# A change to a kernel

A Trainium2 kernel in raw Bass for eight cores. Each change is traced through the code before it is run; then its result is given, and at the end why.

## The inputs

From the reference program:

~~~python
D_MODEL = 1024
BATCH = 8
SEQ = 2048
DEPTH = 1
DEC_BATCH = 128
DEC_SEQ = 4
PAST_LEN = 16384
PAGE_SIZE = 128
N_META = 16
POOL_WIDTH = D_MODEL // 2
POOL_WINDOWS = (2, 4, 8, 16)
POOL_GROUPS = len(POOL_WINDOWS)
POOL_GROUP_DIM = POOL_WIDTH // POOL_GROUPS
POOL_BUF = max(POOL_WINDOWS) - 1
GLA_HEADS = 4
GLA_WIDTH = D_MODEL // 2
GLA_DV = GLA_WIDTH // GLA_HEADS
GLA_DK = GLA_DV // 2
GLA_KW = GLA_HEADS * GLA_DK
GLA_GATE_RANK = 16
GLA_TAU = 16.0
GLA_CHUNK = 64
D_FF = -(-8 * D_MODEL // (3 * 256)) * 256
EPS = 1e-6
_IN_SIZES = (POOL_WIDTH, GLA_KW, GLA_KW, GLA_WIDTH, GLA_WIDTH, GLA_GATE_RANK, D_MODEL, D_MODEL)
IN_DIM = sum(_IN_SIZES)
IN_SPLIT_IDX = tuple(int(s) for s in np.cumsum(_IN_SIZES)[:-1])
kernel_name = 'hybrid_pool_gla_gated_decoder_step'
def setup_inputs(seed: int = 0) -> dict:
    key = jax.random.key(seed)
    ks = jax.random.split(key, 20)
    f32 = jnp.float32
    nrm = lambda k, s, sc: jax.random.normal(k, s, f32) * sc
    return {
        'x_prompt': nrm(ks[0], (BATCH, SEQ, D_MODEL), 1.0),
        'x_sample': nrm(ks[1], (DEC_BATCH, DEC_SEQ, D_MODEL), 1.0),
        'state_pool': nrm(ks[2], (DEPTH, DEC_BATCH, POOL_BUF, POOL_WIDTH), 1.0),
        'state_gla': nrm(ks[3], (DEPTH, DEC_BATCH, GLA_HEADS, GLA_DK, GLA_DV), 1.0),
        'meta_tokens': nrm(ks[4], (N_META, D_MODEL), 1.0),
        'g_mix': 1.0 + nrm(ks[5], (DEPTH, D_MODEL), 0.05),
        'w_in': nrm(ks[6], (DEPTH, D_MODEL, IN_DIM), D_MODEL ** -0.5),
        'w_gk_up': nrm(ks[7], (DEPTH, GLA_GATE_RANK, GLA_KW), GLA_GATE_RANK ** -0.5),
        'b_gk': nrm(ks[8], (DEPTH, GLA_KW), 0.01),
        'w_pool_group': nrm(ks[9], (DEPTH, POOL_GROUPS, POOL_GROUP_DIM, POOL_GROUP_DIM), POOL_GROUP_DIM ** -0.5),
        'pool_scale': 1.0 + nrm(ks[10], (DEPTH, POOL_WIDTH), 0.1),
        'w_pool_proj': nrm(ks[11], (DEPTH, POOL_WIDTH, D_MODEL), POOL_WIDTH ** -0.5),
        'g_gla_norm': 1.0 + nrm(ks[12], (DEPTH, GLA_DV), 0.05),
        'w_gla_proj': nrm(ks[13], (DEPTH, GLA_WIDTH, D_MODEL), GLA_WIDTH ** -0.5),
        'w_out': nrm(ks[14], (DEPTH, D_MODEL, D_MODEL), D_MODEL ** -0.5),
        'g_ffn': 1.0 + nrm(ks[15], (DEPTH, D_MODEL), 0.05),
        'w_ffn_in': nrm(ks[16], (DEPTH, D_MODEL, 2 * D_FF), D_MODEL ** -0.5),
        'w_ffn_out': nrm(ks[17], (DEPTH, D_FF, D_MODEL), D_FF ** -0.5),
        'g_final': 1.0 + nrm(ks[18], (D_MODEL,), 0.05),
    }
~~~

## The kernel

This version passes the check below. Parts that the changes do not touch are left out, as marked.

~~~python
import numpy as np
from contextlib import ExitStack
import concourse.bass as bass
import concourse.mybir as mybir
from concourse.bass_utils import run_bass_kernel_spmd
F32 = mybir.dt.float32
BF16 = mybir.dt.bfloat16
AF = mybir.ActivationFunctionType
ALU = mybir.AluOpType
AX = mybir.AxisListType
SZ = {F32: 4, BF16: 2}
D = 1024
NH = 4
DK = 64
DV = 128
DFF = 2816
EPS = 1e-6
SR = 80
NS = 64
PT = 1024
MC = PT + SR
SC = PT
FF_GROUPS = [(0, 6), (6, 8), (14, 8)]
C_ID = 0
C_MA = 128
C_MAS = 256
C_SEG = 336
C_D0 = 354
C_D0S = 866
C_RC = 946
NCS = 1010
# ... lines 32 to 54 left out
class Trk:
    GR = 32
# ... lines 57 to 70 left out
    def _sem(self, name):
        if name not in self.sems:
            self.sems[name] = self.es.enter_context(self.nc.semaphore(name))
            self.tot[name] = 0
        return self.sems[name]
# ... lines 76 to 103 left out
    def _all(self, xs):
        out = []
        for x in xs:
            out.extend(self._keys(x))
        return out
    def _deps(self, reads, writes):
        deps = {}
        def add(s, v):
            if deps.get(s, 0) < v:
                deps[s] = v
# ... lines 114 to 124 left out
    def _wait(self, e, deps, skip=()):
        for s, v in deps.items():
            if s in skip:
                continue
            if self.waited[e].get(s, 0) < v:
                self.eng[e].wait_ge(self.sems[s], v)
                self.waited[e][s] = v
    def _commit(self, ev, reads, writes):
        s, v = ev
        for k in reads:
            r = self.readers.setdefault(k, {})
            if r.get(s, 0) < v:
                r[s] = v
        for k in writes:
            self.lastw[k] = ev
            self.readers[k] = {}
    def op(self, e, fns, reads=(), writes=()):
        if callable(fns):
            fns = [fns]
        reads = self._all(reads)
        writes = self._all(writes)
        deps = self._deps(reads, writes)
        own = 'E_' + e
        self._wait(e, deps, skip=(own,) if e == 'pe' else ())
        ins = None
        for f in fns:
            ins = f(self.eng[e])
        self.tot[own] += 1
        ins.then_inc(self.sems[own], 1)
        self._commit((own, self.tot[own]), reads, writes)
    def dma(self, q, sem, pairs, reads=(), writes=(), **kw):
        self._sem(sem)
        reads = self._all(reads)
        writes = self._all(writes)
        deps = self._deps(reads, writes)
        if self.tot[sem] > 0 and deps.get(sem, 0) < self.tot[sem]:
            deps[sem] = self.tot[sem]
        self._wait(q, deps)
        for (out, in_) in pairs:
            ins = self.eng[q].dma_start(out=out, in_=in_, **kw)
            self.tot[sem] += 16
            ins.then_inc(self.sems[sem], 16)
        self._commit((sem, self.tot[sem]), reads, writes)
    def wait_all(self, e, semnames):
        for s in semnames:
            if self.tot.get(s, 0) > 0 and self.waited[e].get(s, 0) < self.tot[s]:
                self.eng[e].wait_ge(self.sems[s], self.tot[s])
                self.waited[e][s] = self.tot[s]
def build_program():
    nc = bass.Bass("TRN2", target_bir_lowering=False)
    es = ExitStack()
    def din(name, shape):
        return nc.dram_tensor(name, list(shape), F32, kind="ExternalInput").ap()
    def dout(name, shape):
        return nc.dram_tensor(name, list(shape), F32, kind="ExternalOutput").ap()
    xp = din("xp", [2048, D]); xm = din("xm", [SR, D])
    hist = din("hist", [128, 2, 608]); sgla = din("sgla", [128, 16, 2, 128])
    g_mix = din("g_mix", [1, D]); g_ffn = din("g_ffn", [1, D]); g_fin = din("g_final", [1, D])
    g_gn = din("g_gla_norm", [1, 128]); w_gk = din("w_gk", [128, 128]); b_gk = din("b_gk", [128, 2])
    w_pg = din("w_pool_group", [128, 512]); pscale = din("pool_scale", [128, 4])
    w_z = din("w_z", [128, 256])
# ... lines 186 to 188 left out
    cst = din("consts", [128, NCS])
# ... lines 190 to 192 left out
    def sb(name, shape, dt=F32):
        return es.enter_context(nc.sbuf_tensor(name, list(shape), dt))
# ... lines 195 to 200 left out
    qeZ = sb("qeZ", [128, 4, MC], BF16)
    NRING = 4
    ring = [sb(f"ring{i}", [128, 4096], BF16) for i in range(NRING)]
    wz = sb("wz", [128, 256], BF16)
    cs = sb("cs", [128, NCS])
    ident_b = sb("ident_b", [128, 128], BF16)
    gmix_bc = sb("gmix_bc", [128, D]); gffn_bc = sb("gffn_bc", [128, D]); gfin_bc = sb("gfin_bc", [128, D])
    gn_bc = sb("gn_bc", [128, 128])
    pscale_c = sb("pscale_c", [128, 4])
    wpg_b = sb("wpg_b", [128, 512], BF16)
    wgk_s = sb("wgk_s", [128, 128])
    bgk = sb("bgk", [128, 4])
# ... lines 213 to 224 left out
    zrT = sb("zrT", [128, 512])
    sqb = sb("sqb", [128, 512])
    kdm = [sb(f"kdm{i}", [128, 2, 256], BF16) for i in range(2)]
    def f32v(r, off, n):
        return r[:, off // 2:off // 2 + 2 * n].bitcast(F32)
    def bfv(r, off, n):
        return r[:, off // 2:off // 2 + n]
# ... lines 232 to 234 left out
    wtmp = [f32v(R1, i * 2176, 544) for i in range(2)]
    cumb = [f32v(R1, 12672, 1024), f32v(R2, 12288, 1024)]
    Eb = f32v(R2, 0, 4 * 1055).rearrange("p (g n) -> p g n", g=4)
    merged = bfv(R2, 0, 8 * MC).rearrange("p (a n) -> p a n", a=8)
    NX = 3
# ... lines 240 to 248 left out
    hb0 = [bfv(R3, 9216 + k * 2048, 1024) for k in range(4)]
# ... lines 250 to 254 left out
    NB = 8
    banks = [es.enter_context(nc.psum_tensor(f"ps{i}", [128, 512], F32)) for i in range(NB)]
    banks_b = [b[:].bitcast(BF16) for b in banks]
    T = Trk(nc, es)
    T.whole = {f"ps{i}" for i in range(NB)}
    T.split = {"qeZ", "Sf"}
    st = {'rot': list(range(NB)), 'i': 0, 'sg': 0, 'sb': 0, 'tr': 0}
    def nbank():
        st['i'] = (st['i'] + 1) % len(st['rot'])
        return st['rot'][st['i']]
    def nsgt():
        st['sg'] ^= 1
        return sgt[st['sg']]
    def bcast(ap, n):
        return ap.unsqueeze(len(ap.shape)).to_broadcast(list(ap.shape) + [n])
    def pe(fns, reads, writes):
        T.op('pe', fns, reads=reads, writes=writes)
    def act(out, in_, func, scale=1.0, bias=0.0, accum=None):
        rd = [in_] + [x for x in (scale, bias) if not isinstance(x, float)]
        wr = [out] + ([accum] if accum is not None else [])
        if accum is None:
            T.op('act', lambda e: e.activation(out=out, in_=in_, func=func, scale=scale, bias=bias), reads=rd, writes=wr)
        else:
            T.op('act', lambda e: e.activation(out=out, in_=in_, func=func, scale=scale, bias=bias, accum_out=accum),
                 reads=rd, writes=wr)
    def tt(out, a, b, op, eng='dve'):
        T.op(eng, lambda e: e.tensor_tensor(out=out, in0=a, in1=b, op=op), reads=[a, b], writes=[out])
    def stt(out, a, s, b, op0, op1):
        rd = [a, b] + ([] if isinstance(s, float) else [s])
        T.op('dve', lambda e: e.scalar_tensor_tensor(out=out, in0=a, scalar=s, in1=b, op0=op0, op1=op1), reads=rd, writes=[out])
    def cpy(out, in_):
        T.op('dve', lambda e: e.tensor_copy(out=out, in_=in_), reads=[in_], writes=[out])
    def mset(out, v):
        T.op('dve', lambda e: e.memset(out, v), writes=[out])
    def rpow(col, n, r):
        a, b, c = col[0:r, 0:n], col[0:r, n:2 * n], col[0:r, 0:n]
        if n == 1:
            b, c = col[0:r, 1:2], col[0:r, 2:3]
        T.op('pool', lambda e: e.tensor_scalar(out=b, in0=a, scalar1=EPS, scalar2=None, op0=ALU.add), reads=[a], writes=[b])
        tt(c, b, negh[0:r, 0:n], ALU.pow, eng='pool')
        return c
    slabs = []
# ... lines 297 to 300 left out
    sl = {'issued': 0, 'done': [False] * len(slabs), 'next': 0, 'limit': 1}
    def slab_topup():
        while sl['issued'] < min(len(slabs), sl['limit']):
            j = sl['issued']
            if j - NRING >= 0 and not sl['done'][j - NRING]:
                break
            i = j % NRING
            kind, x = slabs[j]
            if kind == 'a':
                dst, src = ring[i][:, :], w_a[x]
            elif kind == 'f':
                dst, src = ring[i][:, :], w_f[x]
            elif kind == 'g':
                dst, src = ring[i][:, 0:3072], w_f2[x]
            else:
                dst, src = ring[i][:, :], sgla.rearrange("p s c v -> p (s c v)")
            T.dma('pool', f'd_ring{i}', [(dst, src)], writes=[dst])
            sl['issued'] += 1
    def next_slab(kind, x):
        slab_topup()
        j = sl['next']; sl['next'] += 1
        assert slabs[j] == (kind, x), (slabs[j], kind, x)
        assert j < sl['issued']
        return j, ring[j % NRING]
    def slab_release(j):
        sl['done'][j] = True
        slab_topup()
    def w8(r):
        return r[:, :].rearrange("p (k n) -> p k n", k=8)
    BLK = {'S': (SC, SR), 'A': (0, 512), 'B': (512, 512), 'X': (0, 368), 'Y': (368, 368), 'Z': (736, 368)}
    UN = {'A': [0, 1, 2, 3], 'B': [4, 5, 6, 7], 'S': ['S']}
    def ucol(u):
        return (SC, SR, 8) if u == 'S' else (u * 128, 128, u)
    def load_x(p, u, q='sp'):
        if u == 'S':
            T.dma(q, 'd_x8', [(xres[0:SR, 8, :], xm[:, :])], writes=[xres[0:SR, 8, :]])
        else:
            t0 = p * PT + u * 128
            T.dma(q, f'd_{q}{u}', [(xres[:, u, :], xp[t0:t0 + 128, :])], writes=[xres[:, u, :]])
    def nstat(xt, jk, r, us):
        col = stat[:, us * 8:us * 8 + 8]
        act(jk[0:r, :], xt, AF.Square, scale=1.0 / 32.0, accum=col[0:r, 0:1])
        return rpow(col, 1, r)
    def napply(xt, hb, g_bc, r, us):
        stt(hb[0:r, :], xt, stat[0:r, us * 8 + 2:us * 8 + 3], g_bc[0:r, :], ALU.mult, ALU.mult)
    def norm_a(xt, hb, g_bc, r, us):
        nstat(xt, hb, r, us)
        napply(xt, hb, g_bc, r, us)
    def norm_b(hb, u):
        c0, r, us = ucol(u)
        b = nbank()
        bb = banks_b[b]
        pe([(lambda e, c=c: e.transpose(out=bb[:, c * 128:c * 128 + r], in_=hb[0:r, c * 128:(c + 1) * 128],
                                        identity=ident_b[0:r, 0:r])) for c in range(8)],
           [hb[0:r, :], ident_b[:, :]], [bb])
        act(hT[:, :, c0:c0 + r], bb.rearrange("p (c n) -> p c n", c=8)[:, :, 0:r], AF.Copy)
    def xpose(out, in_):
        st['tr'] = (st['tr'] + 1) % 4
        T.dma('sp', f"d_tr{st['tr']}", [(out, in_)], reads=[in_], writes=[out], transpose=True)
    def norm_t(hb, u):
        c0, r, us = ucol(u)
        xpose(hT[:, :, c0:c0 + r], hb[0:r, :])
    def mmK(b, rows, n, lw, rx, K):
        out = banks[b][0:rows, 0:n]
        return [(lambda e, k=k: e.matmul(out, lhsT=lw(k), rhs=rx(k), start=(k == 0), stop=(k == K - 1))) for k in range(K)]
    def fm(rg, wk, blk, src=None, K=8):
        c0, n = BLK[blk]
        src = hT if src is None else src
        b = nbank()
        pe(mmK(b, 128, n, wk, lambda k: src[:, k, c0:c0 + n], K), [rg, src[:, 0:K, c0:c0 + n]], [banks[b][:, :]])
        return banks[b][:, 0:n]
    def tm(rg, rk, u, src=None, K=8, n=512):
        c0, r, us = ucol(u)
        src = hT if src is None else src
        b = nbank()
        pe(mmK(b, r, n, lambda k: src[:, k, c0:c0 + r], rk, K), [rg, src[:, 0:K, c0:c0 + r]], [banks[b][:, :]])
        return banks[b][0:r, 0:n]
    def more_slab():
        sl['limit'] += 1
        slab_topup()
    mset(negh[:, :], -0.5)
    act(stat[0:1, 7:8], negh[0:1, 0:1], AF.Square)
    T.dma('act', 'd_id', [(cs[:, 0:128], cst[:, 0:128])], writes=[cs[:, 0:128]])
    load_x(0, 'S', 'pool')
    T.dma('pool', 'd_gm', [(gmix_bc[:, :], g_mix.partition_broadcast(128))], writes=[gmix_bc[:, :]])
    load_x(0, 0, 'pool')
    slab_topup()
    for u in range(1, 6):
        load_x(0, u, 'pool')
    more_slab()
    for u in range(6, 8):
        load_x(0, u, 'pool')
    T.dma('pool', 'd_cs', [(cs[:, 128:NCS], cst[:, 128:NCS])], writes=[cs[:, 128:NCS]])
    T.dma('act', 'd_wgk', [(wgk_s[:, :], w_gk[:, :])], writes=[wgk_s[:, :]])
    T.dma('act', 'd_bgk', [(bgk[:, 0:2], b_gk[:, :])], writes=[bgk[:, 0:2]])
    T.dma('act', 'd_ps', [(pscale_c[:, :], pscale[:, :])], writes=[pscale_c[:, :]])
    T.dma('act', 'd_gn', [(gn_bc[:, :], g_gn.partition_broadcast(128))], writes=[gn_bc[:, :]])
    T.dma('pool', 'd_wz', [(wz[:, :], w_z[:, :])], writes=[wz[:, :]])
    more_slab()
    T.dma('pool', 'd_hi', [(gfin_bc[:, 0:608], hist[:, 0, :]), (gffn_bc[:, 0:608], hist[:, 1, :])],
          writes=[gfin_bc[:, 0:608], gffn_bc[:, 0:608]])
    T.dma('pool', 'd_wpg', [(wpg_b[:, :], w_pg[:, :])], writes=[wpg_b[:, :]])
    more_slab()
    cpy(ident_b[:, :], cs[:, C_ID:C_ID + 128])
    mset(Sf[:, :, :], 0.0)
    T.op('dve', lambda e: e.tensor_scalar(out=bgk[:, 2:4], in0=bgk[:, 0:2], scalar1=-1.0, scalar2=None, op0=ALU.mult),
         reads=[bgk[:, 0:2]], writes=[bgk[:, 2:4]])
    mset(qeZ[:, :, :], 0.0)
    mset(Eb[:, :, 0:15], 0.0)
    done = set()
    def merge(dense, side, t0, t1):
        steps = list(side)
        nst = len(steps)
        acc, k = 0.0, 0
        for cost in dense:
            acc += cost
            want = max(0, min(nst, int(nst * (acc - t0) / (t1 - t0))))
            while k < want:
                steps[k]()
                k += 1
        while k < nst:
            steps[k]()
            k += 1
    final_sems = []
    for p in range(2):
        has_s = (p == 0)
        blks = (['S'] if has_s else []) + ['A', 'B']
        units = (['S'] if has_s else []) + list(range(8))
        done.clear()
        def n1s(i):
            c0, r, us = ucol(units[i])
            nstat(xres[0:r, us, :], hb0[i % 4], r, us)
        def n1a(i):
            c0, r, us = ucol(units[i])
            napply(xres[0:r, us, :], hb0[i % 4], gmix_bc, r, us)
        def prep_bufs(blk):
            n = BLK[blk][1]
            bufs = {'S': prepS, 'A': prepA, 'B': prepB}[blk]
            return [x.rearrange("p (c n) -> p c n", c=2) for x in bufs]
        wzv = wz[:, :].rearrange("p (k n) -> p k n", k=8)
        def prep(blk, ci=0, pp=p):
            c0, n = BLK[blk]
            eT, eiT = prep_bufs(blk)
            cum = cumb[ci][:, 0:2 * n].rearrange("p (c n) -> p c n", c=2)
            d0 = cs[:, C_D0S:C_D0S + SR] if blk == 'S' else cs[:, C_D0:C_D0 + 512]
            def zproj():
                b = nbank()
                fns = []
                for kk in range(4):
                    for g in range(4):
                        k = kk + 4 * (g % 2)
                        fns.append(lambda e, k=k, g=g, kk=kk: e.matmul(banks[b][32 * g:32 * g + 32, 0:n], lhsT=wzv[:, k, :],
                                                                      rhs=hT[:, k, c0:c0 + n], start=(kk == 0), stop=(kk == 3)))
                pe(fns, [wz[:, :], hT[:, :, c0:c0 + n]], [banks[b][:, :]])
                cpy(zrT[:, 0:n], banks[b][:, 0:n])
            def gk():
                outs, fns = [], []
                for c in range(2):
                    out = banks[nbank()][:, 0:n]
                    fns.append(lambda e, c=c, out=out: e.matmul(out, lhsT=wgk_s[64 * c:64 * c + 64, :], rhs=zrT[64 * c:64 * c + 64, 0:n],
                                                                start=True, stop=True))
                    outs.append((out, nsgt()[:, 0:n]))
                pe(fns, [wgk_s[:, :], zrT[:, 0:n]], [o for o, _ in outs])
                for c, (out, sg) in enumerate(outs):
                    act(sg, out, AF.Exp, scale=-1.0, bias=bgk[:, 2 + c:3 + c])
                for out, sg in outs:
                    act(sg, sg, AF.Ln, bias=1.0)
                for c, (out, sg) in enumerate(outs):
                    cc = cum[:, c, :]
                    T.op('dve', lambda e, cc=cc, sg=sg: e.tensor_tensor_scan(out=cc, data0=d0, data1=sg, initial=0.0,
                                                                              op0=ALU.mult, op1=ALU.add),
                         reads=[d0, sg], writes=[cc])
            def exps():
                act(eT, cum, AF.Exp, scale=-1.0 / 16.0)
                act(eiT, cum, AF.Exp, scale=1.0 / 16.0)
            def decs():
                if blk == 'S':
                    cpy(decS[:, :, 0:16], eT[:, :, 3:NS:4])
                    cpy(decS[:, :, 16:17], eT[:, :, SR - 1:SR])
                else:
                    k0 = 0 if blk == 'A' else 4
                    cpy(dec[pp][:, :, k0:k0 + 4], eT[:, :, 127:512:128])
            return [zproj, gk, exps, decs]
        def qk(rg, blk):
            c0, n = BLK[blk]
            eT, eiT = prep_bufs(blk)
            w = w8(rg)
            for j in range(4):
                ps = fm(rg[:, :], lambda k: w[:, k, j * 128:(j + 1) * 128], blk)
                c = j % 2
                if j < 2:
                    for e_ in range(2):
                        pr = slice(e_ * 64, e_ * 64 + 64)
                        stt(qeZ[pr, 2 * c + e_, c0:c0 + n], ps[pr, :], DK ** -0.5, eT[pr, c, :], ALU.mult, ALU.mult)
                else:
                    tt(keT[:, c, c0:c0 + n], ps, eiT[:, c, :], ALU.mult)
                    if blk != 'S':
                        u0 = c0 // 128
                        xpose(keTM[:, u0:u0 + 4, c * 128:(c + 1) * 128], keT[:, c, c0:c0 + 512])
                yield 1.73 * n / 512
        def vproj(rg, u):
            c0, r, us = ucol(u)
            w = w8(rg)
            ps = tm(rg[:, :], lambda k: w[:, k, :], u)
            if p == 0:
                cpy(vTM[0:r, us, :], ps)
            else:
                act(vTM[0:r, us, :], ps, AF.Copy)
        def ogproj(rg, u):
            c0, r, us = ucol(u)
            w = w8(rg)
            ps = tm(rg[:, :], lambda k: w[:, k, :], u)
            sg = nsgt()[0:r, 0:512]
            act(sg, ps, AF.Silu)
            g4 = gn_bc[0:r, :].unsqueeze(1).to_broadcast([r, 4, 128])
            tt(G2[0:r, us, :].rearrange("p (h v) -> p h v", h=4), sg.rearrange("p (h v) -> p h v", h=4), g4, ALU.mult)
        def wsums(E, n, g):
            ln = n - 1
            a = wtmp[0][:, 0:ln]
            tt(a, E[:, 1:n], E[:, 0:ln], ALU.add)
            bi, sh = 0, 2
            for lv in range(g):
                ln -= sh
                tt(wtmp[1 - bi][:, 0:ln], wtmp[bi][:, sh:sh + ln], wtmp[bi][:, 0:ln], ALU.add)
                bi = 1 - bi
                sh *= 2
            return wtmp[bi][:, 0:ln]
        def windows(blk, g):
            w = 2 << g
            m = 16 if (blk == 'A' and p == 0) else 0
            e0 = 16 - m if blk == 'A' else 528
            n = 15 + m + 512
            E = Eb[:, g, e0:e0 + n]
            ws = wsums(E, n, g)
            o = 16 - w
            c0 = BLK[blk][0]
            stt(pooled[:, g, c0:c0 + 512], ws[:, o + m:o + m + 512], 1.0 / w, E[:, 15 + m:527 + m], ALU.mult, ALU.subtract)
            if m:
                mt = ws[:, o:o + 16]
                tt(mt, mt, cs[:, C_RC + 16 * g:C_RC + 16 * g + 16], ALU.mult)
                tt(pooled[:, g, SC + NS:SC + SR], mt, E[:, 15:31], ALU.subtract)
        def swindows(g):
            w = 2 << g
            lo, ln = 16 - w, w + 2
            ta = [x[:, 0:288].rearrange("p (s t) -> p s t", s=16) for x in wtmp]
            E = xe[g]
            tt(ta[0][:, :, 0:ln], E[:, :, lo + 1:lo + 1 + ln], E[:, :, lo:lo + ln], ALU.add)
            bi, sh = 0, 2
            for lv in range(g):
                ln -= sh
                tt(ta[1 - bi][:, :, 0:ln], ta[bi][:, :, sh:sh + ln], ta[bi][:, :, 0:ln], ALU.add)
                bi = 1 - bi
                sh *= 2
            assert ln == 4
            stt(pooled[:, g, SC:SC + NS].rearrange("p (s t) -> p s t", s=16), ta[bi][:, :, 0:4], 1.0 / w, E[:, :, 15:19],
                ALU.mult, ALU.subtract)
            if g == 3:
                T.dma('sp', 'd_gf', [(gffn_bc[:, :], g_ffn.partition_broadcast(128)), (gfin_bc[:, :], g_fin.partition_broadcast(128))],
                      writes=[gffn_bc[:, :], gfin_bc[:, :]])
        def pool_mix(blk, g):
            c0, n = BLK[blk]
            b = nbank()
            out = banks[b][:, 0:n]
            pl = pooled[:, g, c0:c0 + n]
            pe([lambda e: e.matmul(out, lhsT=wpg_b[:, g * 128:(g + 1) * 128], rhs=pl, start=True, stop=True)],
               [wpg_b[:, :], pl], [out])
            act(pl, out, AF.Copy, scale=pscale_c[:, g:g + 1])
        def uproj(rg, blk, g):
            w = w8(rg)
            ps = fm(rg[:, :], lambda k: w[:, k, g * 128:(g + 1) * 128], blk)
            if blk == 'S':
                act(Eb[:, g, 15:31], ps[:, NS:SR], AF.Copy)
                act(xe[g][:, :, 15:19], ps[:, 0:NS].rearrange("p (s t) -> p s t", s=16), AF.Copy)
                return
            e0 = 31 if blk == 'A' else 543
            if p > 0 and blk == 'A':
                act(Eb[:, g, 16:31], Ehist[:, g, :], AF.Copy)
            act(Eb[:, g, e0:e0 + 512], ps, AF.Copy)
            if blk == 'B':
                act(Ehist[:, g, :], Eb[:, g, 1040:1055], AF.Copy)
        gpend = []
        def gflush():
            while gpend:
                gpend.pop(0)()
        def gate(kind, half, rg, wg, blist):
            w = w8(rg)
            w4 = wg[:, :].rearrange("p (k n) -> p k n", k=4)
            for blk in blist:
                c0, n = BLK[blk]
                for j in range(4):
                    oc = half * 4 + j
                    ps = fm(rg[:, :], lambda k: w[:, k, j * 128:(j + 1) * 128], blk)
                    sg = nsgt()[:, 0:n]
                    act(sg, ps, AF.Tanh, scale=0.5)
                    gflush()
                    yield 1.73 * n / 512
                    py = fm(wg[:, :], lambda k: w4[:, k, oc * 128:(oc + 1) * 128], blk, src=(pooled if kind == 'a' else ofT), K=4)
                    mg = merged[:, oc, c0:c0 + n]
                    def fin(sg=sg, py=py, mg=mg):
                        if kind == 'a':
                            stt(mg, sg, 1.0, py, ALU.add, ALU.mult)
                        else:
                            stt(sg, sg, 1.0, py, ALU.add, ALU.mult)
                            tt(mg, mg, sg, ALU.add)
                    gpend.append(fin)
                    yield 0.87 * n / 512
        GB = [6, 7]
        ssb = {}
        def gla(u, i):
# ... lines 610 to 612 left out
            am = attm[bi]
            kt = keS if isS else keTM[:, u, :]
            ob = ofb[bi]
            gcol = gst[:, bi * 8:bi * 8 + 8]
            bo = banks[GB[bi]]
            hold = {}
            def sA1():
                b = nbank()
                ps = banks[b]
                psv = ps[0:r, :].rearrange("p (h n) -> p h n", h=4)
                pe([(lambda e, c=c: e.matmul(psv[:, 2 * c:2 * c + 2, 0:r], lhsT=keT[:, c, c0:c0 + r],
                                             rhs=qeZ[:, 2 * c:2 * c + 2, c0:c0 + r], start=True, stop=True)) for c in range(2)],
                   [keT[:, :, c0:c0 + r], qeZ[:, :, c0:c0 + r]], [ps[:, :]])
                mk = cs[0:r, C_MAS:C_MAS + SR] if isS else cs[0:r, C_MA:C_MA + 128]
                tt(am[0:r, :, 0:r], psv[:, :, 0:r], mk.unsqueeze(1).to_broadcast([r, 4, r]), ALU.mult)
                if isS:
                    bt = nbank()
                    pt = banks_b[bt]
                    pe([(lambda e, c=c: e.transpose(out=pt[0:r, c * 128:(c + 1) * 128], in_=keT[:, c, c0:c0 + r], identity=ident_b[:, :]))
                        for c in range(2)], [keT[:, :, c0:c0 + r], ident_b[:, :]], [pt])
                    act(kt[0:r, :], pt[0:r, 0:256], AF.Copy)
            def sB1():
                bs = nbank()
                ps = banks[bs]
                hold['ps'] = ps
                kr = SR if isS else 128
                kl = kt
                if isS:
                    kl = kdm[0][0:SR, 0, :]
                    sg_ = cs[0:SR, C_SEG + 16:C_SEG + 17]
                    T.op('dve', lambda e: e.tensor_scalar(out=kl, in0=kt[0:SR, :], scalar1=sg_, scalar2=None, op0=ALU.mult),
                         reads=[kt[0:SR, :], sg_], writes=[kl])
                pe([(lambda e, h=h: e.matmul(ps[(h % 2) * 64:(h % 2) * 64 + 64, (h // 2) * 128:(h // 2 + 1) * 128],
                                             lhsT=kl[0:kr, h * 64:(h + 1) * 64], rhs=vTM[0:kr, us, h * 128:(h + 1) * 128],
                                             start=True, stop=True)) for h in range(4)],
                   [kl[0:kr, :], vTM[0:kr, us, :]], [ps[:, :]])
                if isS:
                    cpy(Sf[:, :, :], ps[:, 0:256].rearrange("p (c v) -> p c v", c=2))
                    st['dec'] = decS[:, :, 16:17]
                else:
                    for c in range(2):
                        stt(Sf[:, c, :], Sf[:, c, :], st['dec'][:, c, :], ps[:, c * 128:(c + 1) * 128], ALU.mult, ALU.add)
                    st['dec'] = dec[p][:, :, u:u + 1]
                sbo = Sb[st['sb']]
                st['sb'] ^= 1
                for c in range(2):
                    act(Sb[st['sb']][:, c, :], Sf[:, c, :], AF.Copy, scale=st['dec'][:, c, :])
                if not isS:
                    fns = []
                    for h in range(4):
                        hv = slice(h * 128, (h + 1) * 128)
                        fns.append(lambda e, h=h, hv=hv: e.matmul(bo[:, hv], lhsT=am[:, h, :], rhs=vTM[:, us, hv], start=True, stop=False))
                        fns.append(lambda e, h=h, hv=hv: e.matmul(bo[:, hv], lhsT=qeZ[:, h, c0:c0 + 128], rhs=sbo[:, h // 2, :],
                                                                  start=False, stop=True))
                    pe(fns, [am[:, :, :], vTM[:, us, :], qeZ[:, :, c0:c0 + 128], sbo[:, :, :]], [bo[:, :]])
                else:
                    sv = ssb['r'][:, :].rearrange("p (s c v) -> p s c v", s=16, c=2)
                    b1 = nbank()
                    p1 = banks[b1]
                    fns = []
                    for h in range(4):
                        fns.append(lambda e, h=h: e.matmul(p1[:, h * SR:(h + 1) * SR], lhsT=vTM[0:SR, us, h * 128:(h + 1) * 128],
                                                           rhs=am[0:SR, h, 0:SR], start=(h == 0), stop=False, skip_group_check=True))
                    for s in range(16):
                        for c in range(2):
                            o = p1[:, 2 * c * SR:(2 * c + 2) * SR].rearrange("p (e n) -> p e n", e=2)[:, :, 4 * s:4 + 4 * s]
                            fns.append(lambda e, s=s, c=c, o=o: e.matmul(
                                o, lhsT=sv[:, s, c, :], rhs=qeZ[:, 2 * c:2 * c + 2, SC + 4 * s:SC + 4 + 4 * s],
                                start=False, stop=(s == 15 and c == 1), skip_group_check=True))
                    pe(fns, [am[0:SR, :, 0:SR], vTM[0:SR, us, :], ssb['r'][:, :], qeZ[:, :, SC:SC + SR]], [p1[:, :]])
                    slab_release(ssb['j'])
                    oTs = sqb[:, 0:4 * SR]
                    act(oTs, p1[:, 0:4 * SR], AF.Copy)
            def sR():
                if isS:
                    oTs = sqb[:, 0:4 * SR]
                    pe([(lambda e, h=h: e.matmul(bo[0:SR, h * 128:(h + 1) * 128], lhsT=oTs[:, h * SR:(h + 1) * SR],
                                                 rhs=cs[:, C_ID:C_ID + 128], start=True, stop=True)) for h in range(4)],
                       [oTs, cs[:, C_ID:C_ID + 128]], [bo[:, :]])
                sq = sqb[0:r, :]
                act(sq, bo[0:r, :], AF.Square, scale=DV ** -0.5)
                T.op('dve', lambda e: e.tensor_reduce(out=gcol[0:r, 0:4], in_=sq.rearrange("p (h v) -> p h v", h=4), op=ALU.add, axis=AX.X),
                     reads=[sq], writes=[gcol[0:r, 0:4]])
                rpow(gcol, 4, r)
            def sC():
                for h in range(4):
                    hv = slice(h * 128, (h + 1) * 128)
                    stt(ob[0:r, hv], bo[0:r, hv], gcol[0:r, h:h + 1], G2[0:r, us, hv], ALU.mult, ALU.mult)
            def sD():
                xpose(ofT[:, :, c0:c0 + r], ob[0:r, :])
                done.add(('ofT', us))
            return sA1, sB1, sR, sC, sD
        cols = ['X', 'Y', 'Z'] if has_s else ['A', 'B']
        def og_all(rg, extra):
            for k, u in enumerate(units):
                ogproj(rg, u)
                for f in extra[k:k + 1]:
                    f()
            for f in extra[len(units):]:
                f()
        if has_s:
            j_v, rv = next_slab('a', 0)
            nu = len(units)
            pu = {}
            for i in range(nu + 3):
                if i < nu:
                    n1s(i)
                if 1 <= i <= nu:
                    n1a(i - 1)
                if 2 <= i <= nu + 1:
                    norm_b(hb0[(i - 2) % 4], units[i - 2])
                if 3 <= i:
                    vproj(rv, units[i - 3])
                if i == 7:
                    j_u, ru = next_slab('a', 3)
                    for g in range(4):
                        uproj(ru, 'S', g)
                if i >= 8:
                    uproj(ru, 'A', i - 8)
                    windows('A', i - 8)
            uproj(ru, 'A', 3)
            sl['limit'] = len(slabs)
            slab_release(j_v)
            pS, pA, pB = prep('S'), prep('A'), prep('B')
            pS[0]()
            uproj(ru, 'B', 0)
            pS[1]()
            pA[0]()
            windows('A', 3)
            uproj(ru, 'B', 1)
            pS[2]()
            pA[1]()
            pB[0]()
            windows('B', 0)
            uproj(ru, 'B', 2)
            pS[3]()
            pA[2]()
            pB[1]()
            windows('B', 1)
            uproj(ru, 'B', 3)
            pA[3]()
            pB[2]()
            slab_release(j_u)
            T.dma('sp', 'd_pbs', [(pbs[:, 0, :], gfin_bc[:, 0:608]), (pbs[:, 1, :], gffn_bc[:, 0:608])],
                  reads=[gfin_bc[:, 0:608], gffn_bc[:, 0:608]])
            pB[3]()
            j_og, rog = next_slab('a', 2)
            og_all(rog, [lambda: windows('B', 2), lambda: windows('B', 3), lambda: swindows(0), lambda: swindows(1),
                         lambda: swindows(2), lambda: swindows(3)])
        else:
            j_u, ru = next_slab('a', 3)
            j_v, rv = next_slab('a', 0)
            pB = prep('B')
            for u in range(8):
                load_x(1, u)
            for g in range(4):
                uproj(ru, 'A', g)
            for u in range(4):
                vproj(rv, u)
                windows('A', u)
            for g in range(4):
                uproj(ru, 'B', g)
                pB[g]()
            slab_release(j_u)
            for u in range(4, 8):
                vproj(rv, u)
                windows('B', u - 4)
            slab_release(j_v)
            T.dma('sp', 'd_pbp', [(pbp[:, :, :], Ehist[:, :, :])], reads=[Ehist[:, :, :]])
            j_og, rog = next_slab('a', 2)
            og_all(rog, [])
        slab_release(j_og)
        j_qk, rq = next_slab('a', 1)
        if has_s:
            ssb['j'], ssb['r'] = next_slab('ssb', 0)
            for _ in qk(rq, 'S'):
                pass
        for _ in qk(rq, 'A'):
            pass
        st['rot'] = [0, 1, 2, 3, 4, 5]
        sides = []
        gl = [gla(u, i) for i, u in enumerate(units)]
        nU = len(gl)
        sides.append(gl[0][0])
        for t in range(nU + 2):
            if t + 1 < nU:
                sides.append(gl[t + 1][0])
            if 1 <= t <= nU:
                sides.append(gl[t - 1][3])
            if t < nU:
                sides.append(gl[t][1])
            if 1 <= t <= nU:
                sides.append(gl[t - 1][4])
            if t < nU:
                sides.append(gl[t][2])
        hold = {}
        def dense1():
            yield from qk(rq, 'B')
            slab_release(j_qk)
            for b_ in (['S', 'A', 'B'] if has_s else ['A', 'B']):
                for g in range(4):
                    pool_mix(b_, g)
                yield 0.87 * BLK[b_][1] / 512
            j0, r0 = next_slab('a', 4)
            jp, rp = next_slab('a', 5)
            yield from gate('a', 0, r0, rp, cols)
            slab_release(j0)
            j1, r1 = next_slab('a', 6)
            yield from gate('a', 1, r1, rp, cols)
            slab_release(j1)
            slab_release(jp)
            hold['jb'], hold['rb'] = next_slab('a', 7)
            hold['jg'], hold['rg'] = next_slab('a', 8)
            assert all(('ofT', us) in done for us in range(3 if has_s else 4))
            hold['j1'], hold['r1'] = next_slab('a', 9)
            if has_s:
                yield from gate('b', 0, hold['rb'], hold['rg'], cols[:2])
            else:
                yield from gate('b', 0, hold['rb'], hold['rg'], cols[:1])
                yield from gate('b', 1, hold['r1'], hold['rg'], cols[:1])
        merge(dense1(), sides, 2.0, 61.0 if not has_s else 58.0)
        assert all(('ofT', us) in done for us in range(9 if has_s else 8))
        st['rot'] = list(range(NB))
        if has_s:
            for _ in gate('b', 1, hold['r1'], hold['rg'], cols[:1]):
                pass
        for _ in gate('b', 0, hold['rb'], hold['rg'], cols[-1:]):
            pass
        slab_release(hold['jb'])
        for _ in gate('b', 1, hold['r1'], hold['rg'], cols[1:]):
            pass
        gflush()
        slab_release(hold['j1'])
        slab_release(hold['jg'])
        j0, r0 = next_slab('a', 10)
        j1, r1 = next_slab('a', 11)
        prev = []
        def hb_of(u):
            return hbS if u == 'S' else hb1[u]
        def n2a(u):
            c0, r, us = ucol(u)
            napply(xres[0:r, us, :], hb_of(u), gffn_bc, r, us)
        if has_s:
            for i2 in range(2):
                T.dma('sp', f'd_sin{i2}', [(Sall[:, i2 * 2048:(i2 + 1) * 2048], sgla[:, 8 * i2:8 * i2 + 8].rearrange("p s c v -> p (s c v)"))],
                      writes=[Sall[:, i2 * 2048:(i2 + 1) * 2048]])
        def oproj(u, half, rg):
            c0, r, us = ucol(u)
            w = w8(rg)
            ps = tm(rg[:, :], lambda k: w[:, k, :], u, src=merged)
            xh = xres[0:r, us, half * 512:(half + 1) * 512]
            stt(xh, ps, 0.5, xh, ALU.mult, ALU.add)
        for u in list(range(8)) + (['S'] if has_s else []):
            c0, r, us = ucol(u)
            oproj(u, 0, r0)
            oproj(u, 1, r1)
            nstat(xres[0:r, us, :], hb_of(u), r, us)
            prev.append(u)
            if len(prev) > 1:
                v = prev.pop(0)
                n2a(v)
                norm_t(hb_of(v), v)
        slab_release(j0)
        slab_release(j1)
        n2a(prev[0])
        norm_t(hb_of(prev[0]), prev[0])
        sideq = []
        if has_s:
            def smp1(c):
                i2 = c % 2
                for s2 in range(2):
                    sc_ = cs[0:SR, C_SEG + 2 * c + s2:C_SEG + 2 * c + s2 + 1]
                    o = kdm[i2][0:SR, s2, :]
                    T.op('dve', lambda e: e.tensor_scalar(out=o, in0=keS[0:SR, :], scalar1=sc_, scalar2=None, op0=ALU.mult),
                         reads=[keS[0:SR, :], sc_], writes=[o])
# ... lines 888 to 910 left out
            def pf(k):
                t0 = PT + k * 128
                T.dma('sp', f'd_xs{k % NX}', [(xst[k % NX], xp[t0:t0 + 128, :])], writes=[xst[k % NX]])
            def pfs(k):
                nstat(xst[k % NX], hb3[k], 128, k)
            def pfa(k):
                napply(xst[k % NX], hb3[k], gmix_bc, 128, k)
                if k + NX < 8:
                    pf(k + NX)
# ... lines 920 to 928 left out
        def ffn_blk(blk, wgt, wup, rgs, f0, ns):
            c0, n = BLK[blk]
            for j in range(ns):
                pg = fm(rgs[0][:, :], lambda k: wgt[:, k, j * 128:(j + 1) * 128], blk)
                sg = nsgt()[:, 0:n]
                act(sg, pg, AF.Silu)
                pu = fm(rgs[1][:, :], lambda k: wup[:, k, j * 128:(j + 1) * 128], blk)
                tt(actb[:, f0 + j, c0:c0 + n], pu, sg, ALU.mult)
                yield 3.46 * n / 512
        trq = []
        cnt = {'n': 0}
        def tick(every=4):
            cnt['n'] += 1
            if trq:
                trq.pop(0)()
                return
            if cnt['n'] % every == 0 and sideq:
                sideq.pop(0)()
        fslab = 0
        for gi, (f0, nf) in enumerate(FF_GROUPS):
# ... lines 949 to 984 left out
            def down(rg, half, u):
                c0, r, us = ucol(u)
                w = rg[:, 0:nf * 512].rearrange("p (k n) -> p k n", k=nf)
                ps = tm(rg[:, 0:nf * 512], lambda k: w[:, k, :], u, src=actb, K=nf)
                xh = xres[0:r, us, half * 512:(half + 1) * 512]
                tt(xh, xh, ps, ALU.add)
            def final_s(u):
                c0, r, us = ucol(u)
                nstat(xres[0:r, us, :], junk, r, us)
            def final_h(u, h):
                xt = xres[:, u, h * 512:(h + 1) * 512]
                col = stat[:, u * 8:u * 8 + 8]
                act(junk[:, h * 512:(h + 1) * 512], xt, AF.Square, scale=1.0 / 32.0, accum=col[:, 5 + h:6 + h])
            def final_l(u):
                col = stat[:, u * 8:u * 8 + 8]
                T.op('pool', lambda e: e.tensor_scalar(out=col[:, 1:2], in0=col[:, 5:6], scalar1=col[:, 6:7], scalar2=EPS,
                                                       op0=ALU.add, op1=ALU.add), reads=[col[:, 5:7]], writes=[col[:, 1:2]])
                tt(col[:, 2:3], col[:, 1:2], negh[:, 0:1], ALU.pow, eng='pool')
            def final_w(u):
                t0 = p * PT + u * 128
                for h in range(2):
                    xt = xres[:, u, h * 512:(h + 1) * 512]
                    stt(xt, xt, stat[:, u * 8 + 2:u * 8 + 3], gfin_bc[:, h * 512:(h + 1) * 512], ALU.mult, ALU.mult)
                    T.dma('sp', f'd_z{h}', [(y_p[t0:t0 + 128, h * 512:(h + 1) * 512], xt)], reads=[xt])
            def final(u):
                c0, r, us = ucol(u)
                xt = xres[0:r, us, :]
                napply(xt, xt, gfin_bc, r, us)
                if u == 'S':
                    T.dma('sp', f'd_y{us}', [(y_s[:, :], xres[0:NS, us, :])], reads=[xt])
                else:
                    t0 = p * PT + u * 128
                    T.dma('sp', f'd_y{us}', [(y_p[t0:t0 + 128, :], xt)], reads=[xt])
# ... lines 1018 to 1028 left out
            else:
# ... lines 1030 to 1054 left out
                slab_release(j1)
    T.wait_all('sp', [s for s in T.sems if s.startswith('d_')])
    es.close()
    return nc
_CONSTS = None
def kernel(x_prompt, x_sample, state_pool, state_gla, meta_tokens, g_mix, w_in, w_gk_up, b_gk,
# ... lines 1061 to 1063 left out
    if _CONSTS is None:
        _CONSTS = _build_consts()
# ... lines 1066 to 1069 left out
    def tile_k(w):
        k = w.shape[0] // 128
        return w.reshape(k, 128, w.shape[1]).transpose(1, 0, 2).reshape(128, k * w.shape[1])
# ... lines 1073 to 1117 left out
    R = res.results
# ... lines 1119 to 1128 left out
~~~

## The check

Each version is built for the chip and then run in the instruction-level simulator with its race detector on. The run must end, and the outputs must be finite and agree with the reference within bounds. A version can fail by a data race, a semaphore race, a deadlock, NaN or inf, wrong values, a read of memory that it has not written, or a refusal by the build. The simulator fills memory that was never written with NaN and refuses most reads of bytes that still belong to an earlier tile.

## Change 1, to the kernel above

~~~diff
--- before.py
+++ after.py
@@ -380,33 +380,39 @@
         slab_topup()
     mset(negh[:, :], -0.5)
     act(stat[0:1, 7:8], negh[0:1, 0:1], AF.Square)
-    T.dma('act', 'd_id', [(cs[:, 0:128], cst[:, 0:128])], writes=[cs[:, 0:128]])
     load_x(0, 'S', 'pool')
-    T.dma('pool', 'd_gm', [(gmix_bc[:, :], g_mix.partition_broadcast(128))], writes=[gmix_bc[:, :]])
-    load_x(0, 0, 'pool')
+    for u in range(3):
+        load_x(0, u, 'pool')
     slab_topup()
-    for u in range(1, 6):
-        load_x(0, u, 'pool')
-    more_slab()
-    for u in range(6, 8):
-        load_x(0, u, 'pool')
-    T.dma('pool', 'd_cs', [(cs[:, 128:NCS], cst[:, 128:NCS])], writes=[cs[:, 128:NCS]])
-    T.dma('act', 'd_wgk', [(wgk_s[:, :], w_gk[:, :])], writes=[wgk_s[:, :]])
-    T.dma('act', 'd_bgk', [(bgk[:, 0:2], b_gk[:, :])], writes=[bgk[:, 0:2]])
-    T.dma('act', 'd_ps', [(pscale_c[:, :], pscale[:, :])], writes=[pscale_c[:, :]])
-    T.dma('act', 'd_gn', [(gn_bc[:, :], g_gn.partition_broadcast(128))], writes=[gn_bc[:, :]])
-    T.dma('pool', 'd_wz', [(wz[:, :], w_z[:, :])], writes=[wz[:, :]])
-    more_slab()
-    T.dma('pool', 'd_hi', [(gfin_bc[:, 0:608], hist[:, 0, :]), (gffn_bc[:, 0:608], hist[:, 1, :])],
-          writes=[gfin_bc[:, 0:608], gffn_bc[:, 0:608]])
-    T.dma('pool', 'd_wpg', [(wpg_b[:, :], w_pg[:, :])], writes=[wpg_b[:, :]])
-    more_slab()
+    T.dma('sp', 'd_gm', [(gmix_bc[32 * i:32 * i + 1, 512 * i:512 * i + 512], g_mix[0:1, 512 * i:512 * i + 512]) for i in range(2)],
+          writes=[gmix_bc[0:64, :]])
+    T.dma('sp', 'd_id', [(cs[:, 0:128], cst[:, 0:128])], writes=[cs[:, 0:128]])
+    T.dma('sp', 'd_wgk', [(wgk_s[:, :], w_gk[:, :])], writes=[wgk_s[:, :]])
+    T.dma('sp', 'd_bgk', [(bgk[:, 0:2], b_gk[:, :])], writes=[bgk[:, 0:2]])
+    T.dma('sp', 'd_ps', [(pscale_c[:, :], pscale[:, :])], writes=[pscale_c[:, :]])
+    T.dma('sp', 'd_gn', [(gn_bc[:, :], g_gn.partition_broadcast(128))], writes=[gn_bc[:, :]])
+    mset(zrT[0:64, 0:128], 1.0)
+    mset(qeZ[:, :, :], 0.0)
     cpy(ident_b[:, :], cs[:, C_ID:C_ID + 128])
+    gb = [nbank(), nbank()]
+    pe([(lambda e, i=i: e.matmul(banks[gb[i]][:, :], lhsT=zrT[32 * i:32 * i + 1, 0:128],
+                                 rhs=gmix_bc[32 * i:32 * i + 1, 512 * i:512 * i + 512], start=True, stop=True)) for i in range(2)],
+       [zrT[0:64, 0:128], gmix_bc[0:64, :]], [banks[gb[0]][:, :], banks[gb[1]][:, :]])
+    cpy(gmix_bc[:, 0:512], banks[gb[0]][:, :])
+    act(gmix_bc[:, 512:1024], banks[gb[1]][:, :], AF.Copy)
     mset(Sf[:, :, :], 0.0)
-    T.op('dve', lambda e: e.tensor_scalar(out=bgk[:, 2:4], in0=bgk[:, 0:2], scalar1=-1.0, scalar2=None, op0=ALU.mult),
-         reads=[bgk[:, 0:2]], writes=[bgk[:, 2:4]])
-    mset(qeZ[:, :, :], 0.0)
     mset(Eb[:, :, 0:15], 0.0)
+    def load_cs():
+        T.dma('pool', 'd_cs', [(cs[:, 128:NCS], cst[:, 128:NCS])], writes=[cs[:, 128:NCS]])
+    def load_hist():
+        T.dma('pool', 'd_hi', [(gfin_bc[:, 0:608], hist[:, 0, :]), (gffn_bc[:, 0:608], hist[:, 1, :])],
+              writes=[gfin_bc[:, 0:608], gffn_bc[:, 0:608]])
+        T.dma('pool', 'd_wz', [(wz[:, :], w_z[:, :])], writes=[wz[:, :]])
+    def load_wpg():
+        T.dma('pool', 'd_wpg', [(wpg_b[:, :], w_pg[:, :])], writes=[wpg_b[:, :]])
+    loads = {0: [lambda: load_x(0, 3, 'pool')], 1: [lambda: load_x(0, 4, 'pool')],
+             2: [lambda: load_x(0, 5, 'pool'), lambda: load_x(0, 6, 'pool'), lambda: load_x(0, 7, 'pool'), load_cs, more_slab],
+             4: [load_hist], 5: [more_slab], 6: [load_wpg], 7: [more_slab]}
     done = set()
     def merge(dense, side, t0, t1):
         steps = list(side)
@@ -430,6 +436,8 @@
         def n1s(i):
             c0, r, us = ucol(units[i])
             nstat(xres[0:r, us, :], hb0[i % 4], r, us)
+            for f in (loads.get(i, []) if has_s else []):
+                f()
         def n1a(i):
             c0, r, us = ucol(units[i])
             napply(xres[0:r, us, :], hb0[i % 4], gmix_bc, r, us)
@@ -452,7 +460,7 @@
                         fns.append(lambda e, k=k, g=g, kk=kk: e.matmul(banks[b][32 * g:32 * g + 32, 0:n], lhsT=wzv[:, k, :],
                                                                       rhs=hT[:, k, c0:c0 + n], start=(kk == 0), stop=(kk == 3)))
                 pe(fns, [wz[:, :], hT[:, :, c0:c0 + n]], [banks[b][:, :]])
-                cpy(zrT[:, 0:n], banks[b][:, 0:n])
+                act(zrT[:, 0:n], banks[b][:, 0:n], AF.Copy)
             def gk():
                 outs, fns = [], []
                 for c in range(2):
@@ -542,7 +550,7 @@
         def swindows(g):
             w = 2 << g
             lo, ln = 16 - w, w + 2
-            ta = [x[:, 0:288].rearrange("p (s t) -> p s t", s=16) for x in wtmp]
+            ta = [x[:, 608:896].rearrange("p (s t) -> p s t", s=16) for x in (gfin_bc, gffn_bc)]
             E = xe[g]
             tt(ta[0][:, :, 0:ln], E[:, :, lo + 1:lo + 1 + ln], E[:, :, lo:lo + ln], ALU.add)
             bi, sh = 0, 2
@@ -640,7 +648,7 @@
                 if isS:
                     kl = kdm[0][0:SR, 0, :]
                     sg_ = cs[0:SR, C_SEG + 16:C_SEG + 17]
-                    T.op('dve', lambda e: e.tensor_scalar(out=kl, in0=kt[0:SR, :], scalar1=sg_, scalar2=None, op0=ALU.mult),
+                    T.op('pool', lambda e: e.tensor_scalar(out=kl, in0=kt[0:SR, :], scalar1=sg_, scalar2=None, op0=ALU.mult),
                          reads=[kt[0:SR, :], sg_], writes=[kl])
                 pe([(lambda e, h=h: e.matmul(ps[(h % 2) * 64:(h % 2) * 64 + 64, (h // 2) * 128:(h // 2 + 1) * 128],
                                              lhsT=kl[0:kr, h * 64:(h + 1) * 64], rhs=vTM[0:kr, us, h * 128:(h + 1) * 128],
@@ -712,27 +720,46 @@
                 f()
         if has_s:
             j_v, rv = next_slab('a', 0)
-            nu = len(units)
-            pu = {}
-            for i in range(nu + 3):
-                if i < nu:
-                    n1s(i)
-                if 1 <= i <= nu:
-                    n1a(i - 1)
-                if 2 <= i <= nu + 1:
-                    norm_b(hb0[(i - 2) % 4], units[i - 2])
-                if 3 <= i:
-                    vproj(rv, units[i - 3])
-                if i == 7:
-                    j_u, ru = next_slab('a', 3)
-                    for g in range(4):
-                        uproj(ru, 'S', g)
-                if i >= 8:
-                    uproj(ru, 'A', i - 8)
-                    windows('A', i - 8)
+            def nb(i):
+                norm_b(hb0[i % 4], units[i])
+            def vp(i):
+                vproj(rv, units[i])
+            n1s(0)
+            n1s(1)
+            n1a(0)
+            n1s(2)
+            n1a(1)
+            nb(0)
+            n1s(3)
+            n1a(2)
+            nb(1)
+            n1a(3)
+            nb(2)
+            nb(3)
+            vp(0)
+            n1s(4)
+            vp(1)
+            n1s(5)
+            n1a(4)
+            vp(2)
+            for i in range(4, 9):
+                nb(i)
+                if i + 2 < 9:
+                    n1s(i + 2)
+                if i + 1 < 9:
+                    n1a(i + 1)
+                vp(i - 1)
+            vp(8)
+            slab_release(j_v)
+            j_u, ru = next_slab('a', 3)
+            sl['limit'] = len(slabs)
+            slab_topup()
+            for g in range(4):
+                uproj(ru, 'S', g)
+            for g in range(3):
+                uproj(ru, 'A', g)
+                windows('A', g)
             uproj(ru, 'A', 3)
-            sl['limit'] = len(slabs)
-            slab_release(j_v)
             pS, pA, pB = prep('S'), prep('A'), prep('B')
             pS[0]()
             uproj(ru, 'B', 0)
@@ -757,8 +784,7 @@
                   reads=[gfin_bc[:, 0:608], gffn_bc[:, 0:608]])
             pB[3]()
             j_og, rog = next_slab('a', 2)
-            og_all(rog, [lambda: windows('B', 2), lambda: windows('B', 3), lambda: swindows(0), lambda: swindows(1),
-                         lambda: swindows(2), lambda: swindows(3)])
+            og_all(rog, [lambda: windows('B', 2), lambda: windows('B', 3)])
         else:
             j_u, ru = next_slab('a', 3)
             j_v, rv = next_slab('a', 0)
@@ -809,13 +835,24 @@
         def dense1():
             yield from qk(rq, 'B')
             slab_release(j_qk)
-            for b_ in (['S', 'A', 'B'] if has_s else ['A', 'B']):
+            for b_ in ['A', 'B']:
                 for g in range(4):
                     pool_mix(b_, g)
                 yield 0.87 * BLK[b_][1] / 512
             j0, r0 = next_slab('a', 4)
             jp, rp = next_slab('a', 5)
-            yield from gate('a', 0, r0, rp, cols)
+            if has_s:
+                for i_, cost in enumerate(gate('a', 0, r0, rp, cols[:1])):
+                    if i_ < 4:
+                        swindows(i_)
+                    yield cost
+                for i_, cost in enumerate(gate('a', 0, r0, rp, cols[1:2])):
+                    if i_ < 4:
+                        pool_mix('S', i_)
+                    yield cost
+                yield from gate('a', 0, r0, rp, cols[2:])
+            else:
+                yield from gate('a', 0, r0, rp, cols)
             slab_release(j0)
             j1, r1 = next_slab('a', 6)
             yield from gate('a', 1, r1, rp, cols)
~~~

### Trace

1. Hunks, in order.
 - Prologue: small loads move to `sp`. `gmix_bc` is built from two row pieces through ones-matmuls into two PSUM banks. `qeZ` is zeroed earlier. The `tensor_scalar` writing `bgk[:, 2:4]` goes. `load_cs`, `load_hist`, `load_wpg` and the `loads` table appear.
 - `n1s`: runs `loads.get(i)` in pass 0.
 - `zproj`: the `zrT` evacuation moves from `dve` to `act`.
 - `swindows`: scratch moves from `wtmp` to columns 608:896 of `gfin_bc` and `gffn_bc`.
 - `sB1`: the `kdm[0]` scaling moves to `pool`.
 - Pass-0 front: the loop is unrolled, and `slab_release(j_v)` and the full limit move.
 - `og_all`: loses the four `swindows` calls.
 - `dense1`: `swindows` runs inside gate column X, and `pool_mix('S', ...)` inside column Y.

2. Is the new gain broadcast legal and ordered? `d_gm` writes row 0, columns 0:512, and row 32, columns 512:1024, declared as `gmix_bc[0:64, :]`. `mset(zrT[0:64, 0:128], 1.0)` supplies ones. Each matmul has K=1, M=128, N=512 in F32, giving 512*4 = 2048 bytes, one bank. Operands start at partitions 0 and 32, two row tiles. The Trainium skill's PSUM page warns about different row tiles writing one bank together. The two `nbank()` calls return 1 and 2, different banks, so that warning is met.

3. Do the copies overwrite the matmul inputs too early? The `pe` call declares reads of `gmix_bc[0:64, :]` and writes of both banks. The `cpy` and `act` read those banks, so each waits for `E_pe`. `then_inc` is on the last matmul; the TensorE page says matmuls complete in order. Rows other than 0 and 32 are not read before being overwritten. The two destination halves are disjoint and together cover 1024 columns. `n1a(0)` comes later and reads all 1024 columns. Closed.

4. Are all x tiles loaded before `nstat`? Prologue: S and tiles 0, 1, 2, which serve units 0 to 3. `n1s(0)` loads tile 3 for unit 4; `n1s(1)` loads tile 4 for unit 5; `n1s(2)` loads tiles 5, 6, 7 for units 6, 7, 8. Each load is emitted before its `n1s`. `load_cs` at i=2 precedes `windows('A', 0)`. `load_hist` at i=4 precedes the four `uproj(ru, 'S', g)` writes of `xe`. `wz` arrives at i=4 before `pS[0]()`, and `wpg_b` at i=6 before the first `pool_mix`.

5. Is `hb0[i % 4]` reused too soon? `n1s(4)` takes slot 0 after `nb(0)`, and `n1s(5)` takes slot 1 after `nb(1)`. In the loop, i=4 gives `nb(4)`, `n1s(6)` on slot 2 after `nb(2)`, `n1a(5)`, `vp(3)`. i=6 gives `nb(6)`, `n1s(8)` on slot 0 after `nb(4)`, `n1a(7)`, `vp(5)`. i=8 gives `nb(8)`, `vp(7)`, and then `vp(8)` follows. All nine units are normalised, transposed and projected once.

6. Can the slab ring stall? The limit starts at 1, and `more_slab` at i=2, 5 and 7 raises it to 4, filling four slots. `slab_release(j_v)` allows a fifth only when the limit grows, which the next lines do. The second `next_slab` takes index 1, already issued. No cycle appears.

7. Is the `swindows` scratch safe? 16*18 = 288, and 608+288 = 896, within 1024 and outside the history columns 0:608. Tracking is by the tile's own keys. `d_pbs` only reads 0:608. The `d_gf` load is emitted at g=3 after the scratch and `xe` reads, and declares both whole tiles as written. The first use of `gffn_bc` as gains is `n2a`, after `dense1`.

8. Is pooled S ready before a gate reads it? X covers columns 0:368 and Y covers 368:736, both below `SC` = 1024. X has 8 yields, so `i_` 0 to 3 run all four `swindows`; Y likewise runs all four `pool_mix('S', i_)`. Z covers 736:1104 and starts afterwards. The 16 meta columns were written by `windows('A', g)`. Closed.

9. The moved operations on engines: `act` reads PSUM into `zrT`, which is allowed. `pool` reads `keS` and a `cs` column and writes `kdm[0]`, all SBUF, so the GpSimd ban on PSUM is not touched. `T.op` adds waits for both.

10. The removed block next: who writes `bgk[:, 2:4]`? The tile is `sb("bgk", [128, 4])`. `d_bgk` writes only `bgk[:, 0:2]`. The former negation `out=bgk[:, 2:4], in0=bgk[:, 0:2], scalar1=-1.0` is deleted, and none of the added lines restores it. Could `gk` have changed to match? The hunk there changes only `cpy(zrT...)`. The line numbers shift by 8 at both 452/460 and 542/550, and the diff prints no hunk between. `gk` still says `act(sg, out, AF.Exp, scale=-1.0, bias=bgk[:, 2 + c:3 + c])`.

11. Does anything stop it? `_deps` is left out, but no write touches these columns, and the missing write leaves no wait that cannot be met, so this is neither deadlock nor race. The first use is `pS[1]()` for block S, with bias columns 2 and 3. Unwritten SBUF holds NaN. Exp of `-x + NaN` is NaN on all 128 partitions; the ScalarE page gives NaN to NaN for exp. `Ln` keeps it, the scan carries it into `cum`, and `exps` puts it in `eT` and `eiT`. Those multiply into `qeZ` and `keT`, then the attention scores, state and outputs. Masking by multiplication does not remove NaN.

12. Other left-out parts (`__init__`, `_keys`, `_build_consts`, parts of `gla`, `kernel`, `smp2`) are unchanged and are not judged here. The new gain broadcast, ring order and scratch all close. The certain fault is the bias in `gk`, met on every schedule early in pass 0. Its root is an unwritten read, so a report under that name is possible. Since the memory is NaN-filled and belongs to no earlier tile, the expected form is NaN on the way through the Exp.

Verdict before the run: it produces NaN or inf (chance of passing: 2 in 100).

### Result

The version read memory that it had not written, or went out of bounds.

~~~text
RuntimeError: Attempt to read data for sbuf tensor bgk (id: 27) accessed memory that's uninitialized
~~~

## Trying a fix

Step 10 found this fault. The message names `bgk`, the `[128, 4]` tile of which `d_bgk` fills only `bgk[:, 0:2]`; `gk` reads `bgk[:, 2 + c:3 + c]` as its Exp bias. A repair has to supply the negated columns 2:4 before `pS[1]()`, on an engine that sees `d_bgk` complete.

~~~diff
--- before.py
+++ after.py
@@ -402,4 +402,6 @@
     act(gmix_bc[:, 512:1024], banks[gb[1]][:, :], AF.Copy)
     mset(Sf[:, :, :], 0.0)
+    T.op('dve', lambda e: e.tensor_scalar(out=bgk[:, 2:4], in0=bgk[:, 0:2], scalar1=-1.0, scalar2=None, op0=ALU.mult),
+         reads=[bgk[:, 0:2]], writes=[bgk[:, 2:4]])
     mset(Eb[:, :, 0:15], 0.0)
     def load_cs():
~~~

The restored `tensor_scalar` writes both bias columns; its declared read waits for `d_bgk`, and the later `act` reads wait for its write. It adds one `dve` increment, no memory and no cycle, since `d_bgk` depends on nothing later. The remaining risk is a second fault that the first hid, for instance in the `gmix_bc` build, the moved loads or the later `swindows`, all of which the trace found closed. Chance of passing: 85 in 100.

The patched version passed the check.

The pass confirms that the two unwritten columns stopped the failing version. For the check only, it also confirms that no second fault lay behind them; the patched version was not run on a chip. The patch cures the fault, because Exp again gets the negated bias. It restores one deleted instruction at a later place in the prologue and keeps the rest of the change. No hunk was tested alone, so none is proven separately.

## Why change 1 failed

The rule that decides the case comes from the message: the simulator refuses an activation's read of a bias in SBUF that was never written, so the run stops there and no value reaches an output. Before the change, the `dve` `tensor_scalar` protected the read in `gk`: it filled both bias columns in the prologue, with its reads and writes declared. The fault would be there on a chip too, though none was run: the ScalarE page of the Trainium skill gives `func(scale * in + bias)`, so leftover bytes would act as the gate bias.

The trace in hindsight. Step 10 decided it, and step 11 placed the first use in `pS[1]()`. The predicted form did not come. Step 11 follows "Exp of `-x + NaN`" on into the outputs, and step 12 says "the expected form is NaN on the way through the Exp". The run ended at the read itself, a form that step 12 mentioned only as possible. Step 7's "Tracking is by the tile's own keys" rests on the left-out `_keys`. The pass of the patched version settles, for the check only, the doubts over the gain broadcast, the slab order and the `swindows` scratch.

To carry over. When a prologue is rewritten and a derived constant's instruction disappears, list every column of its tile and match each later reader to a writer. If a column that is read as an activation's bias has none, expect the simulator to refuse the read before any NaN can spread.
